# A change to a kernel

A Trainium2 kernel in raw Bass. Each change is traced through the code before it is run; then its result is given, and at the end why.

## The inputs

From the reference program:

~~~python
D_MODEL = 1024
BATCH = 1
SEQ = 512
DEPTH = 1
GRID_W = 64
CTX_LEN = 256
HG_HEADS = 4
HG_HEAD_DIM = 128
HG_WIDTH = HG_HEADS * HG_HEAD_DIM
DN_HEADS = 4
DN_HEAD_DIM = 128
DN_WIDTH = DN_HEADS * DN_HEAD_DIM
MIX_WIDTH = HG_WIDTH + DN_WIDTH
HG_CHUNK = 32
DN_CHUNK = 64
CONV_SIZE = 3
N_GROUPS = 4
EXPERTS_PER_GROUP = 4
N_EXPERTS = N_GROUPS * EXPERTS_PER_GROUP
TOP_K_IN_GROUP = 2
EXPERT_FF = 512
NORM_EPS = 1e-6
IN_SPLITS = [HG_WIDTH] * 5 + [DN_WIDTH] * 4 + [DN_HEADS] * 4
IN_COLS = sum(IN_SPLITS)
DEPTH_2 = 2
HEAD_DIM = 64
ROPE_THETA = 10000.0
Q_BLOCK = 128
EPS = 1e-6
N_MOD = 6
DIFF_HEADS = 4
DIFF_QK_DIM = HEAD_DIM
DIFF_V_DIM = 2 * HEAD_DIM
GQA_Q_HEADS = 8
GQA_KV_HEADS = 2
GQA_GROUP = GQA_Q_HEADS // GQA_KV_HEADS
ATTN_IN = DIFF_HEADS * (4 * DIFF_QK_DIM + DIFF_V_DIM) + (GQA_Q_HEADS + 2 * GQA_KV_HEADS) * HEAD_DIM
ATTN_OUT = DIFF_HEADS * DIFF_V_DIM + GQA_Q_HEADS * HEAD_DIM
SGU_DIM = D_MODEL
SGU_GROUPS = 4
SGU_CHUNK = 128
FFN_DIM = 2816
CONV_W = 3
def setup_inputs(seed=0):
    out = dict(first_inputs(seed))
    for name, value in second_inputs(seed + 1).items():
        if name != "x":
            out[name + "_2"] = value
    return out
def setup_inputs(seed=0):
    import zlib
    import numpy as np
    out = dict(_drawn_inputs(seed))
    spreads = {}
    factors = {'ctx': 3.984,
     'c_ctx': 6.634,
     'norm1_w': 7.722,
     'norm2_w': 6.238,
     'hg_norm_w': 8.0,
     'dn_norm_w': 8.0,
     'b_group': 8.0,
     'b_expert': 29.238,
     'final_norm_w': 2.741,
     'diff_lq1_2': 22.328,
     'diff_lq2_2': 3.477,
     'diff_lk2_2': 2.988,
     'diff_subln_2': 13.068,
     'gqa_q_norm_2': 8.0,
     'gqa_k_norm_2': 8.0,
     'sgu_b_s_2': 7.483,
     'ffn_conv_b_2': 19.026,
     'ffn_norm_2': 3.804,
     'diff_lk1_2': 8.0,
     'sgu_v_norm_2': 6.918}
    for name, (base, spread) in spreads.items():
        noise = np.random.default_rng([zlib.crc32(name.encode()), seed]).standard_normal(out[name].shape)
        drawn = base * np.exp(spread * noise) if base else spread * noise
        out[name] = jnp.asarray(drawn.astype(out[name].dtype))
    for name, factor in factors.items():
        out[name] = (out[name] * factor).astype(out[name].dtype)
    return out
~~~

## The kernel

This version passes the check below. Parts that the changes do not touch are left out, as marked.

~~~python
from contextlib import ExitStack
import concourse.bass as bass
from concourse import mybir
F32 = mybir.dt.float32
U32 = mybir.dt.uint32
ALU = mybir.AluOpType
ACT = mybir.ActivationFunctionType
X = mybir.AxisListType.X
P = 128
D = 1024
KD = D // P
SEQ = 512
CTX = 256
TOK = CTX + SEQ
NC = TOK // P
NX = SEQ // P
NCC = CTX // P
BANK = 512
# ... lines 19 to 21 left out
EPS = 1e-6
# ... lines 23 to 26 left out
N_EXP = 16
FF = 512
FFN = 2816
NF = FFN // P
KV = 1280
def build(nc, ins, out, stop=None, dbg=None, skip=()):
    ctx = ExitStack()
    with ctx:
# ... lines 35 to 41 left out
        xres = sb("xres", [P, NX, D])
        ring = sb("ring", [P, RING, SLOT])
        hT = sb("hT", [P, KD, SEQ])
        hcT = sb("hcT", [P, KD, CTX])
        cols = sb("cols", [P, 7, P])
        levm = sb("levm", [P, LEVELS, 2, P])
        cmask = sb("cmask", [P, 4, P])
        ident = sb("ident", [P, P])
        ones = sb("ones", [P, P])
        gate = sb("gate", [P, 2, D])
        modv = sb("modv", [P, 176])
        stat = sb("stat", [P, 64])
# ... lines 54 to 60 left out
        ps = ctx.enter_context(nc.psum_tensor("ps", [P, 8, BANK], F32))
        def at(off, *shape):
            n = 1
            for k in shape:
                n *= k
            assert off + n <= ARENA, (off, shape)
            v = arena[:, off:off + n]
            names = "abcdef"[:len(shape)]
            if len(shape) == 1:
                return v
            return v.rearrange(f"p ({' '.join(names)}) -> p {' '.join(names)}",
                               **{k: m for k, m in zip(names, shape)})
# ... lines 73 to 82 left out
        def bc(ap, shape, axis):
            return ap.unsqueeze(axis).broadcast_to(shape)
        class Stream:
# ... lines 86 to 111 left out
            def pay(self, step=None):
                if self.owed:
                    (step if step is not None else self.eng.drain()).then_inc(s["chunk_used"], 1)
                    self.owed = False
        class Chain:
            def __init__(self, eng, name):
                self.eng, self.sem, self.n, self.base = eng, s[name], 0, 0
            def mark(self, step):
                step.then_inc(self.sem, 1)
                self.n += 1
                return self.n
            def wait(self, n=None):
                self.eng.wait_ge(self.sem, self.base + (self.n if n is None else n))
            def link(self, step):
                self.mark(step)
                self.wait()
# ... lines 128 to 134 left out
        def meet(eng, who):
            k = meetings[who] = meetings.get(who, 0) + 1
            eng.drain().then_inc(s["stage_done"], 1)
            eng.wait_ge(s["stage_done"], 4 * k)
        w_in = ins["w_in"][0].rearrange("(k p) n -> p k n", p=P)
# ... lines 140 to 146 stand in the diff
        MOE = int(on("moe"))
        rows = at(0, 7, P)
# ... lines 149 to 168 left out
        def sp_consts(sp):
            for t, r, src in ROWS:
                sp.dma_start(rows[r:r + src.shape[0], t, :], src).then_inc(s["rows_in"], 16)
            sp.dma_start(aldt[:, 0, :], ins["dn_a_log"].rearrange("l d h -> l (d h)").broadcast_to([P, 8])).then_inc(s["rows_in"], 16)
            sp.dma_start(aldt[:, 1, :], ins["dn_dt_bias"].rearrange("l d h -> l (d h)").broadcast_to([P, 8])).then_inc(s["rows_in"], 16)
            sp.dma_start(hgw[:, 0, :], ins["hg_norm_w"].broadcast_to([P, P])).then_inc(s["rows_in"], 16)
            sp.dma_start(hgw[:, 1, :], ins["dn_norm_w"].broadcast_to([P, P])).then_inc(s["rows_in"], 16)
# ... lines 176 to 207 left out
        def dve_consts(v, ch):
# ... lines 209 to 211 left out
            v.sem_inc(s["sel_ready"], 1)
# ... lines 213 to 232 left out
        def modcol(j, sec, k, cx=0, n=1):
            if j < 2 and sec < 2:
                o = 64 * j + 16 * sec + 2 * k + cx
            elif j < 2:
                o = 64 * j + 32 + 8 * (sec - 2) + k
            else:
                o = 128 + 8 * sec + k
            return modv[:, o:o + n]
# ... lines 241 to 244 left out
        def sp_mods(W, count):
            n0 = mods["sp"]["done"]
# ... lines 247 to 285 left out
        def act_mod_final(a, n):
# ... lines 287 to 290 left out
            for c in range(4):
                k = 4 * half + c
                last = a.activation(modcol(j, sec, k, 0, two), ps[:, 6 + n % 2, 2 * c:2 * c + two], ACT.Identity,
                                    bias=mod_bias(j, sec, k), scale=mod_norm(j, sec, k) if sec in (1, 4) else 1.0)
# ... lines 295 to 332 left out
        def rstd(v, a_wait, ch, src, n, dim, mul=1.0):
# ... lines 334 to 341 left out
        nidx = {"act": 0, "dve": 0, "pe": 0}
        def act_norm(a, x, T, junk, dst, which, cx, xn, ss):
            n = nidx["act"] = nidx["act"] + 1
            for m in range(T):
                last = a.activation(xn[:, m, :], x[:, m, :], ACT.Square, accum_out=ss[:, m:m + 1])
            last.then_inc(s["sumsq"], 1)
            a.wait_ge(s["mean_ready"], n)
            a.activation(ss[:, 0:T], ss[:, 0:T], ACT.Sqrt).then_inc(s["root"], 1)
            if dst is None:
                return
            for k in range(1, KD, 2):
                a.wait_ge(s["xnT_ps"], KD * (nidx["hT"] if False else tcount["act"]) + k + 1)
                a.activation(dst[:, k, :], ps[:, k, 0:T * P], ACT.Identity,
                             bias=modcol(*which, k, cx), scale=modcol(which[0], which[1] + 1, k, cx))
            tcount["act"] += 1
        tcount = {"act": 0, "dve": 0, "pe": 0}
        def dve_norm(v, ch, x, T, dst, which, cx, xn, ss):
            n = nidx["dve"] = nidx["dve"] + 1
            v.wait_ge(s["sumsq"], n)
            v.tensor_scalar(ss[:, 0:T], ss[:, 0:T], 1.0 / D, EPS, ALU.mult, ALU.add).then_inc(s["mean_ready"], 1)
            v.wait_ge(s["root"], n)
            ch.link(v.reciprocal(ss[:, 0:T], ss[:, 0:T]))
            for m in range(T):
                last = v.tensor_scalar(xn[:, m, :], x[:, m, :], ss[:, m:m + 1], None, ALU.mult)
            last.then_inc(s["xn_ready"], 1)
            if dst is None:
                return
            for k in range(0, KD, 2):
                v.wait_ge(s["xnT_ps"], KD * tcount["dve"] + k + 1)
                v.tensor_scalar(dst[:, k, :], ps[:, k, 0:T * P], modcol(which[0], which[1] + 1, k, cx),
                                modcol(*which, k, cx), ALU.mult, ALU.add)
            tcount["dve"] += 1
        def pe_norm(pe, T, xn):
            n = nidx["pe"] = nidx["pe"] + 1
            pe.wait_ge(s["xn_ready"], n)
            for k in range(KD):
                for m in range(T):
                    last = pe.transpose(ps[:, k, m * P:(m + 1) * P], xn[:, m, k * P:(k + 1) * P], ident[:, :])
                last.then_inc(s["xnT_ps"], 1)
        cres = at(8192, NCC, D)
        xn_buf = at(0, NX, D)
        njunk = at(12288, D)
# ... lines 384 to 868 left out
        def dve_dn(v, ch, p):
# ... lines 870 to 919 left out
            v.tensor_scalar(dss, dss, EPS, None, ALU.add).then_inc(s["stage_mean"], 1)
# ... lines 921 to 923 left out
            v.tensor_tensor(qk, qk, bc(dss, [P, 20, P], 2), ALU.mult).then_inc(s["qk_normed"], 1)
# ... lines 925 to 977 left out
            for c in range(NX):
# ... lines 979 to 987 left out
                v.tensor_tensor(o_sb[:, c, 512 + p * CW:512 + (p + 1) * CW].rearrange("p (h x) -> p h x", h=2),
                                zb[:, 0:2, :], ps[:, b + 1, 0:2 * P].rearrange("p (h x) -> p h x", h=2), ALU.add).then_inc(s["do_out"], 1)
# ... lines 990 to 1015 left out
        def pe_out(pe, W):
# ... lines 1017 to 1019 left out
            for q in range(4):
                w = W.take(KD)
                for m in range(NX):
# ... lines 1023 to 1025 left out
                    for k in range(KD):
                        last = pe.matmul(ps[:, u % 8, 0:CW], hT[:, k, m * P:(m + 1) * P], w[:, k, :],
                                         start=(k == 0), stop=(k == KD - 1))
                        if k == 0:
# ... lines 1030 to 1036 stand in the diff
            v.wait_ge(s["gate_out"], n + 1)
            for u in range(16):
# ... lines 1039 to 1045 left out
        def pool_out(g, tmp):
            n = tally["pool"]["out"]
            for u in range(16):
# ... lines 1049 to 1051 left out
                g.tensor_tensor(x, x, tmp[:, u % TP, :], ALU.add).then_inc(s["added"], 1)
# ... lines 1053 to 1060 left out
        def act_wout(a):
            gate_rows_out(a, 0, lambda o, x: a.activation(o, x, ACT.Copy))
            a.wait_ge(s["stage_mean"], 3)
            a.activation(hss, hss, ACT.Sqrt).then_inc(s["stage_root"], 1)
            a.wait_ge(s["srcT_ready"], 1)
            for m in range(NX):
                a.dma_start(xres[:, m, :], ins["x"][0, m * P:(m + 1) * P, :]).then_inc(s["x_back"], 16)
            act_transpose_out(a)
        def dve_wout(v, ch):
# ... lines 1070 to 1072 left out
            v.tensor_scalar(hss, hss, 1.0 / P, EPS, ALU.mult, ALU.add).then_inc(s["stage_mean"], 1)
# ... lines 1074 to 1077 left out
            for b in range(2):
                for m in range(NX):
                    o = o_sb[:, m, b * 512:(b + 1) * 512].rearrange("p (h x) -> p h x", x=P)
                    last = v.tensor_tensor(o, o, bc(hgw[:, b, :], [P, 4, P], 1), ALU.mult)
# ... lines 1082 to 1084 left out
        def pe_wout(pe, W):
            pe_gate_rows(pe, 0)
# ... lines 1087 to 1096 stand in the diff
        N_PAIR = 2 * SEQ
        ITEMS = N_PAIR // P + N_EXP - 1
        mo = Place(5120)
        aT = mo(4, P)
        sg = mo(4, P)
# ... lines 1102 to 1104 left out
        yg = mo(2, NX, D)
# ... lines 1106 to 1109 left out
        both = mo(NX, N_EXP)
        rank = mo(NX, N_EXP)
        tmp_e = mo(2, NX, N_EXP)
        slot = mo(2, NX)
        wgt = mo(2, NX)
        n_e = mo(N_EXP)
# ... lines 1116 to 1122 stand in the diff
        items_in = moe_in.rearrange("(n p) d -> n p d", p=P)
        items_out = moe_out.rearrange("(n p) d -> n p d", p=P)
# ... lines 1125 to 1127 left out
                sp.dma_start(items_in[n], zeros).then_inc(s["items_zeroed"], 16)
        def sp_router(sp):
# ... lines 1130 to 1137 stand in the diff
            sp.wait_ge(s["item_experts"], 1)
            with sp.Fori(0, ITEMS) as i:
                W.loop(i, RING)
                e = sp.value_load(etab[0:1, bass.ds(i, 1)], min_val=0, max_val=N_EXP - 1)
# ... lines 1142 to 1148 left out
                sp.wait_ge(s["item_pe"], i * 4 + 1)
                sp.dma_start(xt, items_in[bass.ds(i + 1, 1), :, :].rearrange("a p d -> p (a d)")).then_inc(s["xt_in"], 16)
            W.end(ITEMS)
        def pe_moe(pe, W):
            pe_norm(pe, NX, xn_buf)
# ... lines 1154 to 1182 stand in the diff
                pe.wait_ge(s["item_act"], i * 2 + 1)
                for t in range(2):
                    for c in range(2):
                        w = W.take(4)
                        for k in range(4):
                            for f in range(4):
# ... lines 1189 to 1191 left out
                                if k == 0 and f == 0:
                                    W.pay(last)
                        if c == 0:
                            W.done()
# ... lines 1196 to 1202 stand in the diff
                    if c:
                        pe.wait_ge(s["item_dve"], i * 3 + 3)
                    for k in range(2):
                        for half in range(2):
                            last = pe.matmul(ps[:, 2 + half, :], aT[:, 2 * c + k, :], w[:, k, half * 512:(half + 1) * 512],
                                             start=(c == 0 and k == 0), stop=(c == 1 and k == 1))
                            if k == 0 and half == 0:
                                W.pay(last)
                    if c == 0:
# ... lines 1212 to 1226 stand in the diff
                                        bias=modcol(0, 3, k), scale=modcol(0, 4, k))
                return last
            a.dma_start(items_out[ITEMS], xn_buf[:, 0, :]).then_inc(s["item_out"], 16)
            a.wait_ge(s["item_pe"], 1)
            modulated().then_inc(s["item_act"], 1)
            with a.Fori(0, ITEMS) as i:
                a.wait_ge(s["item_pe"], i * 4 + 2)
                a.activation(sg, ps[:, 0, :].rearrange("p (j t) -> p j t", j=4), ACT.Silu).then_inc(s["item_act"], 1)
                a.wait_ge(s["item_pe"], i * 4 + 4)
# ... lines 1236 to 1241 stand in the diff
            ch.link(v.tensor_tensor(pre[:, :, 2:3], pre[:, :, 1:2], eq[:, :, 1:2], ALU.add))
            ch.link(v.tensor_tensor(pre[:, :, 3:4], pre[:, :, 2:3], eq[:, :, 2:3], ALU.add))
            ch.link(v.tensor_scalar(pre, pre, 0.0, None, ALU.is_equal))
            ch.link(v.tensor_tensor(dst, eq, pre, ALU.mult))
# ... lines 1246 to 1253 stand in the diff
            v.tensor_tensor(dg, G, mx[:, :, 0:1].broadcast_to(b4), ALU.subtract).then_inc(s["router_exp"], 1)
            first_of(v, ch, og, eq, pre)
            v.wait_ge(s["router_act"], 1)
            ch.link(v.reduce_sum(gw[:, :, 0:1], dg, axis=X))
            ch.link(v.reciprocal(gw[:, :, 0:1], gw[:, :, 0:1]))
# ... lines 1259 to 1273 left out
            for j, o in enumerate((o1, o2)):
                ch.mark(v.tensor_copy(wgt[:, j, :], mm[:, :, 1 + j]))
                ch.mark(v.tensor_tensor(sel[:, j].rearrange("p m (g e) -> p m g e", g=4), bc(og, [P, NX, 4, 4], 3),
                                        bc(o, [P, NX, 4, 4], 2), ALU.mult))
# ... lines 1278 to 1286 stand in the diff
                                               op0=ALU.is_gt, op1=ALU.add))
            ch.link(v.tensor_copy(c_e[:, 1, :], c_e[:, 0, :]))
            cur, d = 1, 1
            while d < N_EXP:
# ... lines 1291 to 1300 left out
            ch.link(v.scalar_tensor_tensor(out=rank, in0=bc(c_e[:, 0, :], [P, NX, N_EXP], 1), scalar=thr[:, 1:2],
                                           in1=rank, op0=ALU.mult, op1=ALU.add))
            for j in range(2):
                ch.mark(v.tensor_tensor(tmp_e[:, j], sel[:, j], rank, ALU.mult))
            ch.wait()
            for j in range(2):
# ... lines 1307 to 1312 stand in the diff
            dve_router(v, ch)
            def modulated():
                for k in range(4):
                    last = v.tensor_scalar(xg[:, k, :], ps[:, 4, k * P:(k + 1) * P], modcol(0, 4, k),
                                           modcol(0, 3, k), ALU.mult, ALU.add)
                return last
            v.wait_ge(s["item_pe"], 1)
            modulated().then_inc(s["item_dve"], 1)
            with v.Fori(0, ITEMS) as i:
                v.wait_ge(s["item_pe"], i * 4 + 3)
                v.wait_ge(s["item_act"], i * 2 + 2)
                v.tensor_tensor(aT, sg, ps[:, 1, :].rearrange("p (j t) -> p j t", j=4), ALU.mult).then_inc(s["item_dve"], 1)
                v.wait_ge(s["item_pe"], i * 4 + 4)
                modulated().then_inc(s["item_dve"], 1)
                v.wait_ge(s["item_pe"], i * 4 + 5)
                v.wait_ge(s["item_out"], i * 16 + 16)
                for half in range(2):
# ... lines 1330 to 1342 stand in the diff
            g.wait_ge(s["xn_ready"], 3)
            g.wait_ge(s["slots_ready"], 1)
            for m in range(NX):
                for j in range(2):
                    g.indirect_dma_start(out=rows, out_offset=bass.IndirectOffsetOnAxis(ap=slot_i[:, j, m:m + 1], axis=0),
                                         in_=xn_buf[:, m, :], in_offset=None).then_inc(s["tokens_sent"], 16)
            g.wait_ge(s["item_out"], 16 * (ITEMS + 1))
            for m in range(NX):
# ... lines 1351 to 1359 stand in the diff
        def dve_final(v, ch, i):
            n = nidx["dve"] = nidx["dve"] + 1
            ss = stat[:, 0:4]
            v.wait_ge(s["sumsq"], n)
# ... lines 1364 to 1370 stand in the diff
                last.then_inc(s["final_ready"], 1)
# ... lines 1372 to 1413 left out
            return 512 + P * h if h < 4 else 1536
# ... lines 1415 to 1421 stand in the diff
            sp.dma_start(qkw[:, 0, :], ins["gqa_q_norm_2"].broadcast_to([P, HD])).then_inc(s["attn_in"], 16)
            sp.dma_start(qkw[:, 1, :], ins["gqa_k_norm_2"].broadcast_to([P, HD])).then_inc(s["attn_in"], 16)
            sp.dma_start(subw[:, :], ins["diff_subln_2"].broadcast_to([P, P])).then_inc(s["attn_in"], 16)
# ... lines 1425 to 1468 left out
        def act_aproj(a):
            u = 0
            for i, (q, kind, off) in enumerate(APIECES):
                for m in atiles(kind):
# ... lines 1473 to 1493 left out
                    if i in (5, 6, 7) and u == AENDS[i - 1] + 1:
                        a.wait_ge(s["stage_mean"], KB + i - 5)
                        a.activation(norm_ss(i - 1), norm_ss(i - 1), ACT.Sqrt).then_inc(s["stage_root"], 1)
# ... lines 1497 to 1513 left out
        def head_norm(v, ch, i, parts, w):
            ss, o = norm_ss(i), 0
# ... lines 1516 to 1522 left out
            v.tensor_scalar(ss, ss, 1.0 / HD, EPS, ALU.mult, ALU.add).then_inc(s["stage_mean"], 1)
# ... lines 1524 to 1536 left out
        def dve_aproj(v, ch):
# ... lines 1538 to 1540 left out
            v.reduce_sum(lams[:, 0:2], l4[:, :, 0, :], axis=X).then_inc(s["stage_mean"], 1)
# ... lines 1542 to 1620 left out
        def act_attn(a):
            for u in range(AU + 1):
                if u < AU:
                    if u >= 2:
                        a.wait_ge(s["pt_ps"], u - 1)
                    for q in range(2):
                        a.wait_ge(s["negmax"], 2 * u + q + 1)
                        a.activation(Pm[u % 2][:, q, :], ps[:, 2 * q:2 * q + 2, :].rearrange("p a b -> p (a b)")[:, 0:TOK],
                                     ACT.Exp, bias=asm[:, u % 4, q:q + 1],
                                     accum_out=asm[:, u % 4, 4 + q:5 + q]).then_inc(s["exp_done"], 1)
# ... lines 1631 to 1640 left out
        def dve_attn(v, ch):
            for u in range(AU + 2):
                if u < AU:
                    t = asm[:, u % 4, :]
                    v.wait_ge(s["score2_ps"], u + 1)
                    for q in range(2):
                        v.reduce_max(t[:, q:q + 1], ps[:, 2 * q:2 * q + 2, :].rearrange("p a b -> p (a b)")[:, 0:TOK],
                                     axis=X, negate=True).then_inc(s["negmax"], 1)
# ... lines 1649 to 1711 left out
        NPAIR = NF // 2
# ... lines 1713 to 1722 left out
        def pe_ffn(pe, W, l):
# ... lines 1724 to 1726 left out
            n0 = 4 * NPAIR * l
# ... lines 1728 to 1762 left out
        def act_ffn(a, ch, l):
            act_norm(a, xres, NX, njunk, hT, (1 + l, 3), 0, xn_buf, stat[:, 0:4])
            a.drain().then_inc(s["h2_act"], 1)
            n0 = 4 * NPAIR * l
            for f, (j, kind) in enumerate(ffn_units()):
# ... lines 1768 to 1772 left out
                a.activation(z, ps[:, f % 8, :], ACT.Identity, bias=col(4 + 2 * l, 2 * NF + t),
                             scale=col(3 + 2 * l, 2 * NF + t)).then_inc(s["mid_tap"], 1)
# ... lines 1775 to 1780 left out
        def dve_ffn(v, ch, l):
            dve_norm(v, ch, xres, NX, hT, (1 + l, 3), 0, xn_buf, stat[:, 0:4])
            v.drain().then_inc(s["h2_dve"], 1)
            n0 = 4 * NPAIR * l
            for f, (j, kind) in enumerate(ffn_units()):
                z = (zu if kind else zg)[:, j % NZ, :]
                t = j + NF * kind
                v.wait_ge(s["mid_tap"], n0 + f + 1)
                ch.link(v.scalar_tensor_tensor(out=z[:, 1:SEQ], in0=ps[:, f % 8, 0:SEQ - 1], scalar=col(3 + 2 * l, t),
                                               in1=z[:, 1:SEQ], op0=ALU.mult, op1=ALU.add))
                v.scalar_tensor_tensor(out=z[:, 0:SEQ - 1], in0=ps[:, f % 8, 1:SEQ], scalar=col(4 + 2 * l, t),
                                       in1=z[:, 0:SEQ - 1], op0=ALU.mult, op1=ALU.add).then_inc(s["conv_out"], 1)
# ... lines 1793 to 1800 left out
        def pool_ffn(g, l):
            n0 = 4 * NPAIR * l
            for j in range(NF):
                g.wait_ge(s["zg_silu"], NF * l + j + 1)
                g.wait_ge(s["conv_out"], n0 + 4 * (j // 2) + 3 + j % 2)
                g.tensor_tensor(fa[:, j, :], zg[:, j % NZ, :], zu[:, j % NZ, :], ALU.mult).then_inc(s["fa_ready"], 1)
            for u in range(8):
# ... lines 1808 to 1810 left out
                g.tensor_tensor(x, x, ftmp[:, m, :], ALU.add).then_inc(s["fadded"], 1)
# ... lines 1812 to 1818 left out
        def sp_sgu(sp, W):
# ... lines 1820 to 1822 left out
            sp.wait_ge(s["stage_done"], 4 * (STAGES.index("norm3") + 1 - len(skip)))
            sp.dma_start(ws[:, :, :], ins["sgu_w_s_2"][0].rearrange("g p q -> p g q")).then_inc(s["sgu_in"], 16)
            sp.dma_start(vw[:, :], ins["sgu_v_norm_2"].broadcast_to([P, D])).then_inc(s["sgu_in"], 16)
# ... lines 1826 to 1851 left out
        def act_sgu(a):
# ... lines 1853 to 1861 left out
            a.activation(stat[:, 0:4], stat[:, 0:4], ACT.Sqrt).then_inc(s["stage_root"], 1)
        def dve_sgu(v, ch):
# ... lines 1864 to 1866 left out
            v.tensor_scalar(stat[:, 0:4], stat[:, 0:4], 1.0 / D, EPS, ALU.mult, ALU.add).then_inc(s["stage_mean"], 1)
# ... lines 1868 to 1883 left out
        def _(sp):
            W = Stream(sp)
            sp_consts(sp)
            for m in range(NX):
                sp.dma_start(xres[:, m, :], ins["x"][0, m * P:(m + 1) * P, :]).then_inc(s["x_in"], 16)
# ... lines 1889 to 1910 left out
            if on("sgu"):
                sp_sgu(sp, W)
            if on("sguout"):
                sp_out(W, ins["sgu_w_out_2"][0])
            if on("ffn1"):
# ... lines 1916 to 1922 stand in the diff
                sp.wait_ge(s["stage_done"], 4 * (upto - len(skip)))
                nd = {"hg0": 256, "hg1": 512}.get(stop, 1024)
                n0 = 512 if "hg0" in skip and stop in ("dn0", "dn1") else 0
                sp.dma_start(dbg["arena"].rearrange("p (a b) -> p a b", b=1024)[:, :, n0:nd], at(0, 4, 1024)[:, :, n0:nd]).then_inc(s["out_sent"], 16)
                sp.dma_start(dbg["hT"], hT[:, :, :]).then_inc(s["out_sent"], 16)
                sp.dma_start(dbg["hcT"], hcT[:, :, :]).then_inc(s["out_sent"], 16)
                sp.dma_start(dbg["xres"][:, :, n0:], xres[:, :, n0:]).then_inc(s["out_sent"], 16)
                sp.wait_ge(s["out_sent"], 64)
        @block.tensor
        def _(pe):
# ... lines 1933 to 1940 left out
            if on("norm1"):
                pe_norm(pe, NX, xn_buf)
                pe.wait_ge(s["hT_out"], 1)
                pe.wait_ge(s["hT_out2"], 1)
# ... lines 1945 to 1954 left out
            if on("wout"):
                pe_wout(pe, W)
# ... lines 1957 to 1968 stand in the diff
                meet(pe, "pe")
            if on("attn"):
                pe_attn(pe)
                meet(pe, "pe")
            if on("awout"):
# ... lines 1974 to 1998 left out
        def _(a):
            ch = Chain(a, "act_steps")
            meet(a, "act")
            if on("mod1"):
                for m in range(NCC):
                    a.dma_start(cres[:, m, :], ins["ctx"][0, m * P:(m + 1) * P, :]).then_inc(s["ctx_in"], 16)
# ... lines 2005 to 2007 left out
            if on("norm1"):
                a.wait_ge(s["x_in"], 64)
                act_norm(a, xres, NX, njunk, hT, (0, 0), 0, xn_buf, stat[:, 0:4])
                a.drain().then_inc(s["hT_out"], 1)
                a.wait_ge(s["ctx_in"], 32)
# ... lines 2013 to 2022 left out
            if on("wout"):
                act_wout(a)
# ... lines 2025 to 2039 stand in the diff
                meet(a, "act")
            if on("attn"):
                act_attn(a)
                meet(a, "act")
            if on("awout"):
# ... lines 2045 to 2065 left out
        def _(v):
# ... lines 2067 to 2071 left out
            if on("norm1"):
                v.wait_ge(s["x_in"], 64)
                dve_norm(v, ch, xres, NX, hT, (0, 0), 0, xn_buf, stat[:, 0:4])
                v.drain().then_inc(s["hT_out2"], 1)
                v.wait_ge(s["ctx_in"], 32)
# ... lines 2077 to 2086 left out
            if on("wout"):
                dve_wout(v, ch)
# ... lines 2089 to 2101 stand in the diff
                meet(v, "dve")
            if on("attn"):
                dve_attn(v, ch)
                meet(v, "dve")
            if on("awout"):
# ... lines 2107 to 2125 left out
            if on("final"):
                v.sem_inc(s["x_done"], 1)
# ... lines 2128 to 2130 left out
        def _(g):
# ... lines 2132 to 2149 left out
            if on("wout"):
                pool_wout(g)
                meet(g, "pool")
# ... lines 2153 to 2161 stand in the diff
            if on("attn"):
                pass
                meet(g, "pool")
            if on("awout"):
# ... lines 2166 to 2200 left out
    arrays, ins = {}, {}
# ... lines 2202 to 2204 left out
        ins[name] = nc.dram_tensor("in_" + name, a.shape, mybir.dt.from_np(a.dtype), kind="ExternalInput").ap()
# ... lines 2206 to 2209 left out
~~~

## The check

Each version is built for the chip and then run in the instruction-level simulator with its race detector on. The run must end, and the outputs must be finite and agree with the reference within bounds. A version can fail by a data race, a semaphore race, a deadlock, NaN or inf, wrong values, a read of memory that it has not written, or a refusal by the build. The simulator fills memory that was never written with NaN and refuses most reads of bytes that still belong to an earlier tile.

## Change 1, to the kernel above

~~~diff
--- before.py
+++ after.py
@@ -140,7 +140,7 @@
         def cols_of(w, c0, n=CW):
             return w[:, :, c0:c0 + n]
         HGQ, HGI, HGG, HGF, HGB, DNQ, DNK, DNV, DNZ = (512 * j for j in range(9))
-        STAGES = ["consts", "mod1", "norm1", "hg0", "hg1", "dn0", "dn1", "wout", "moe", "norm2", "proj", "attn", "awout", "ffn0", "norm3", "sgu", "sguout", "ffn1", "final"]
+        STAGES = ["consts", "mod1", "norm1", "hg0", "hg1", "dn0", "dn1", "wout", "moe", "proj", "attn", "awout", "ffn0", "norm3", "sgu", "sguout", "ffn1", "final"]
         upto = len(STAGES) if stop is None else STAGES.index(stop) + 1
         def on(name):
             return STAGES.index(name) < upto and name not in skip
@@ -1030,7 +1030,6 @@
                             W.pay(last)
                     last.then_inc(s["out_ps"], 1)
                 W.done()
-            W.pay()
             tally["pe"]["out"] = n + 1
         def dve_out(v, tmp):
             n = tally["dve"]["out"]
@@ -1087,10 +1086,9 @@
             pe_transpose_in(pe, o_sb, NX)
             pe_out(pe, W)
         def pool_wout(g):
+            g.memset(wr, 0.0)
             g.wait_ge(s["x_back"], 64)
             pool_out(g, wo_tmp)
-        wr = at(4096, KD, 20)
-        br = at(4096 + 160, 20)
         lg = at(4300, NX, 20)
         rt = at(4500, 12, NX, 4)
         re4 = at(4700, NX, 4, 4)
@@ -1116,7 +1114,14 @@
         c_e = mo(3, N_EXP)
         item_e = mo(ITEMS, N_EXP)
         item_f = mo(ITEMS)
+        wr = mo(KD, 32)
+        br = mo(20)
+        sel20 = mo(20)
+        rpart = mo(BANK)
+        tot = mo(2, NX, N_EXP)
         assert mo.off <= ARENA
+        c2 = yg[:, 0, 0:2]
+        xn2 = yg[:, 0, 2:4]
         zeros = at(22064, D)
         moe_in = nc.dram_tensor("moe_in", [(ITEMS + 1) * P, D], F32).ap()
         moe_out = nc.dram_tensor("moe_out", [(ITEMS + 1) * P, D], F32).ap()
@@ -1130,8 +1135,8 @@
             sp.wait_ge(s["stage_done"], 4 * (STAGES.index("wout") + 1 - len(skip)))
             sp.dma_start(wr[:, :, 0:4], ins["w_group"][0].rearrange("(k p) n -> p k n", p=P)).then_inc(s["router_in"], 16)
             sp.dma_start(wr[:, :, 4:20], ins["w_expert"][0].rearrange("(k p) n -> p k n", p=P)).then_inc(s["router_in"], 16)
-            sp.dma_start(br[0:1, 0:4], ins["b_group"]).then_inc(s["router_in"], 16)
-            sp.dma_start(br[0:1, 4:20], ins["b_expert"]).then_inc(s["router_in"], 16)
+            sp.dma_start(br[:, 0:4], ins["b_group"].broadcast_to([P, 4])).then_inc(s["router_in"], 16)
+            sp.dma_start(br[:, 4:20], ins["b_expert"].broadcast_to([P, 16])).then_inc(s["router_in"], 16)
         def sp_moe(sp, W):
             sp.wait_ge(s["tokens_sent"], 16 * 2 * NX)
             sp.dma_start(xt, items_in[0]).then_inc(s["xt_in"], 16)
@@ -1154,29 +1159,36 @@
             pe.wait_ge(s["router_in"], 64)
             pe.wait_ge(s["h2_act"], 1)
             pe.wait_ge(s["h2_dve"], 1)
+            for c in range(2):
+                for g in range(4):
+                    pe.matmul(ps[32 * g:32 * g + 32, 0, :], wr[:, 4 * c + g, :], hT[:, 4 * c + g, :],
+                              start=(c == 0), stop=(c == 1), tile_position=(0, 32 * g))
+            pe.matmul(ps[:, 1, 128:256], ones[:, :], cmask[:, 3, :], start=True, stop=True).then_inc(s["router_ps"], 1)
+            pe.wait_ge(s["router_part"], 1)
+            pe.wait_ge(s["sel_ready"], 2)
             for m in range(NX):
-                o = ps[:, 0, m * 20:(m + 1) * 20]
-                for k in range(KD):
-                    pe.matmul(o, hT[:, k, m * P:(m + 1) * P], wr[:, k, :], start=(k == 0), stop=False)
-                last = pe.matmul(o, ones[0:1, :], br[0:1, :], start=False, stop=True)
-            pe.matmul(ps[:, 1, 128:256], ones[:, :], cmask[:, 3, :], start=True, stop=True).then_inc(s["router_ps"], 1)
+                last = pe.matmul(ps[:, 2, m * 20:(m + 1) * 20], rpart[:, m * P:(m + 1) * P], sel20, start=True, stop=True)
+            last.then_inc(s["router_ps"], 1)
             pe.wait_ge(s["router_dve"], 1)
-            for m in range(NX):
-                o = ps[:, 2, m * N_EXP:(m + 1) * N_EXP]
-                for b in range(m):
-                    pe.matmul(o, ones[:, :], both[:, b, :], start=(b == 0), stop=False)
-                pe.matmul(o, cmask[:, 3, :], both[:, m, :], start=(m == 0), stop=True)
-            for m in range(NX):
-                last = pe.matmul(ps[:, 2, NX * N_EXP:(NX + 1) * N_EXP], ones[:, :], both[:, m, :],
-                                 start=(m == 0), stop=(m == NX - 1))
-            last.then_inc(s["router_ps"], 1)
-            def turn_tokens():
+            both2 = both.rearrange("p m e -> p (m e)")
+            pe.matmul(ps[:, 3, 0:64], cmask[:, 3, :], both2, start=True, stop=True)
+            pe.matmul(ps[:, 3, 64:128], ones[:, :], both2, start=True, stop=True).then_inc(s["router_ps"], 1)
+            pe.wait_ge(s["tail_xn"], 1)
+            pe.wait_ge(s["slots_ready"], 1)
+            for k in range(KD):
+                for m in range(NCC):
+                    last = pe.transpose(ps[:, CB[k // 2], (k % 2) * CTX + m * P:(k % 2) * CTX + (m + 1) * P],
+                                        xn2[:, m, k * P:(k + 1) * P], ident[:, :])
+                last.then_inc(s["xnT_ps"], 1)
+            def turn_tokens(inside):
                 for k in range(KD):
                     last = pe.transpose(ps[:, 4 + k // 4, (k % 4) * P:(k % 4 + 1) * P], xt[:, k * P:(k + 1) * P], ident[:, :])
-                    W.pay(last)
+                    if inside:
+                        W.pay(last)
                 return last
+            assert W.owed
             pe.wait_ge(s["xt_in"], 16)
-            turn_tokens().then_inc(s["item_pe"], 1)
+            turn_tokens(False).then_inc(s["item_pe"], 1)
             pe.wait_ge(s["item_dve"], 1)
             with pe.Fori(0, ITEMS) as i:
                 W.loop(i, RING)
@@ -1196,7 +1208,7 @@
                     last.then_inc(s["item_pe"], 1)
                     W.done()
                 pe.wait_ge(s["xt_in"], i * 16 + 32)
-                turn_tokens().then_inc(s["item_pe"], 1)
+                turn_tokens(True).then_inc(s["item_pe"], 1)
                 pe.wait_ge(s["item_dve"], i * 3 + 2)
                 for c in range(2):
                     w = W.take(2)
@@ -1212,15 +1224,43 @@
                         W.done()
                 last.then_inc(s["item_pe"], 1)
                 W.done()
-                W.pay()
             W.end(ITEMS)
+            for m in range(NX):
+                pe.wait_ge(s["tail_xn"], 2 + m)
+                for k in range(KD):
+                    last = pe.transpose(ps[:, 2 * m + k // 4, (k % 4) * P:(k % 4 + 1) * P], xn_buf[:, m, k * P:(k + 1) * P], ident[:, :])
+                    if k % 4 == 3:
+                        last.then_inc(s["xnT_ps"], 1)
+        CB = [6, 7, 2, 3]
         def act_moe(a):
             act_norm(a, xres, NX, njunk, hT, (0, 3), 0, xn_buf, stat[:, 0:4])
             a.drain().then_inc(s["h2_act"], 1)
+            for m in range(NCC):
+                a.dma_start(c2[:, m, :], ins["ctx_2"][0, m * P:(m + 1) * P, :]).then_inc(s["ctx_in"], 16)
+            a.dma_start(gate[:, 0, :], ins["final_norm_w"].rearrange("(a n) -> a n", a=1).broadcast_to([P, D])).then_inc(s["fw_in"], 16)
+            a.wait_ge(s["router_ps"], 1)
+            a.activation(rpart, ps[:, 0, :], ACT.Copy).then_inc(s["router_part"], 1)
             a.wait_ge(s["router_exp"], 1)
             a.activation(rt[:, 3], rt[:, 3], ACT.Exp).then_inc(s["router_act"], 1)
             a.wait_ge(s["router_exp"], 2)
             a.activation(rt[:, 9, :, 0:1], rt[:, 9, :, 0:1], ACT.Exp).then_inc(s["router_act"], 1)
+            a.wait_ge(s["ctx_in"], 64)
+            n = nidx["act"] = nidx["act"] + 1
+            css = stat[:, 4:6]
+            for m in range(NCC):
+                last = a.activation(xn2[:, m, :], c2[:, m, :], ACT.Square, accum_out=css[:, m:m + 1])
+            last.then_inc(s["sumsq"], 1)
+            a.wait_ge(s["mean_ready"], n)
+            a.activation(css, css, ACT.Sqrt).then_inc(s["root"], 1)
+            a.wait_ge(s["tail_fin"], 1)
+            for m in range(NCC):
+                last = a.activation(xn2[:, m, :], c2[:, m, :], ACT.Copy, scale=css[:, m:m + 1])
+            last.then_inc(s["tail_xn"], 1)
+            for k in range(KD):
+                a.wait_ge(s["xnT_ps"], KD * tcount["act"] + k + 1)
+                a.activation(hcT[:, k, :], ps[:, CB[k // 2], (k % 2) * CTX:(k % 2 + 1) * CTX], ACT.Identity,
+                             bias=modcol(1, 0, k, 1), scale=modcol(1, 1, k, 1))
+            tcount["act"] += 1
             def modulated():
                 for k in range(4, KD):
                     last = a.activation(xg[:, k, :], ps[:, 5, (k - 4) * P:(k - 3) * P], ACT.Identity,
@@ -1236,6 +1276,79 @@
                 modulated().then_inc(s["item_act"], 1)
                 a.wait_ge(s["item_dve"], i * 3 + 4)
                 a.dma_start(items_out[bass.ds(i, 1), :, :].rearrange("a p d -> p (a d)"), ysb).then_inc(s["item_out"], 16)
+            act_tail(a)
+        ss1, ss2 = stat[:, 0:4], stat[:, 8:12]
+        def tail_first(m):
+            return 2 * m if m == 0 else 2 * m - 1
+        def tail_second(m):
+            return min(2 * m + 2, 2 * NX - 1)
+        def act_tail(a):
+            n0 = nidx["act"]
+            for i in range(NX + 3):
+                if 1 <= i <= NX:
+                    m = i - 1
+                    a.wait_ge(s["mean_ready"], n0 + tail_first(m) + 1)
+                    a.activation(ss1[:, m:m + 1], ss1[:, m:m + 1], ACT.Sqrt).then_inc(s["root"], 1)
+                if 2 <= i <= NX + 1:
+                    m = i - 2
+                    a.wait_ge(s["mean_ready"], n0 + tail_second(m) + 1)
+                    a.activation(ss2[:, m:m + 1], ss2[:, m:m + 1], ACT.Sqrt).then_inc(s["root"], 1)
+                if i < NX:
+                    a.wait_ge(s["x_done"], i + 1)
+                    a.activation(xn_buf[:, i, :], xres[:, i, :], ACT.Square, accum_out=ss1[:, i:i + 1]).then_inc(s["sumsq"], 1)
+                if 1 <= i <= NX:
+                    m = i - 1
+                    a.wait_ge(s["tail_fin"], 1 + tail_first(m) + 1)
+                    a.activation(xn_buf[:, m, :], xres[:, m, :], ACT.Square, accum_out=ss2[:, m:m + 1]).then_inc(s["sumsq"], 1)
+                if 2 <= i <= NX + 1:
+                    m = i - 2
+                    a.wait_ge(s["tail_fin"], 1 + tail_second(m) + 1)
+                    a.activation(xn_buf[:, m, :], xres[:, m, :], ACT.Copy, scale=ss2[:, m:m + 1]).then_inc(s["tail_xn"], 1)
+                if i >= 3:
+                    m = i - 3
+                    a.wait_ge(s["xnT_ps"], KD * tcount["act"] + 2 * m + 2)
+                    for k in range(4, KD):
+                        a.activation(hT[:, k, m * P:(m + 1) * P], ps[:, 2 * m + 1, (k - 4) * P:(k - 3) * P], ACT.Identity,
+                                     bias=modcol(1, 0, k), scale=modcol(1, 1, k))
+            nidx["act"] = n0 + 2 * NX
+            tcount["act"] += 1
+        def dve_tail(v, ch):
+            n0 = nidx["dve"]
+            def mean(ss, m, e):
+                v.wait_ge(s["sumsq"], n0 + e + 1)
+                v.tensor_scalar(ss[:, m:m + 1], ss[:, m:m + 1], 1.0 / D, EPS, ALU.mult, ALU.add).then_inc(s["mean_ready"], 1)
+            for i in range(NX + 3):
+                if i < NX:
+                    m = i
+                    v.wait_ge(s[f"y_back{m}"], 32)
+                    ch.link(v.scalar_tensor_tensor(out=xres[:, m, :], in0=yg[:, 0, m, :], scalar=wgt[:, 0, m:m + 1],
+                                                   in1=xres[:, m, :], op0=ALU.mult, op1=ALU.add))
+                    v.scalar_tensor_tensor(out=xres[:, m, :], in0=yg[:, 1, m, :], scalar=wgt[:, 1, m:m + 1],
+                                           in1=xres[:, m, :], op0=ALU.mult, op1=ALU.add).then_inc(s["x_done"], 1)
+                if 1 <= i <= NX:
+                    mean(ss1, i - 1, tail_first(i - 1))
+                if 2 <= i <= NX + 1:
+                    mean(ss2, i - 2, tail_second(i - 2))
+                if 1 <= i <= NX:
+                    m = i - 1
+                    v.wait_ge(s["root"], n0 + tail_first(m) + 1)
+                    ch.link(v.reciprocal(ss1[:, m:m + 1], ss1[:, m:m + 1]))
+                    if m == 0:
+                        v.wait_ge(s["fw_in"], 16)
+                    v.scalar_tensor_tensor(out=xres[:, m, :], in0=xres[:, m, :], scalar=ss1[:, m:m + 1], in1=gate[:, 0, :],
+                                           op0=ALU.mult, op1=ALU.mult).then_inc(s["tail_fin"], 1)
+                if 2 <= i <= NX + 1:
+                    m = i - 2
+                    v.wait_ge(s["root"], n0 + tail_second(m) + 1)
+                    v.reciprocal(ss2[:, m:m + 1], ss2[:, m:m + 1]).then_inc(s["tail_fin"], 1)
+                if i >= 3:
+                    m = i - 3
+                    v.wait_ge(s["xnT_ps"], KD * tcount["dve"] + 2 * m + 1)
+                    for k in range(4):
+                        v.tensor_scalar(hT[:, k, m * P:(m + 1) * P], ps[:, 2 * m, k * P:(k + 1) * P], modcol(1, 1, k),
+                                        modcol(1, 0, k), ALU.mult, ALU.add)
+            nidx["dve"] = n0 + 2 * NX
+            tcount["dve"] += 1
         def first_of(v, ch, dst, eq, pre):
             ch.mark(v.memset(pre[:, :, 0:1], 0.0))
             ch.link(v.tensor_copy(pre[:, :, 1:2], eq[:, :, 0:1]))
@@ -1246,8 +1359,10 @@
         def dve_router(v, ch):
             G, E = lg[:, :, 0:4], lg[:, :, 4:20].rearrange("p m (g e) -> p m g e", g=4)
             mx, eq, og, dg, gw, ei, o1, o2, e2, mm, w4, pre = (rt[:, j] for j in range(12))
-            v.wait_ge(s["router_ps"], 1)
-            ch.link(v.tensor_copy(lg[:, :, :], ps[:, 0, 0:80].rearrange("p (m n) -> p m n", n=20)))
+            v.reduce_sum(sel20, ident[:, :].rearrange("p (g r) -> p r g", g=4)[:, 0:20, :], axis=X).then_inc(s["sel_ready"], 1)
+            v.wait_ge(s["router_ps"], 2)
+            v.wait_ge(s["router_in"], 64)
+            ch.link(v.tensor_tensor(lg[:, :, :], ps[:, 2, 0:80].rearrange("p (m n) -> p m n", n=20), bc(br, [P, NX, 20], 1), ALU.add))
             b4 = [P, NX, 4]
             ch.link(v.reduce_max(mx[:, :, 0:1], G, axis=X))
             ch.link(v.tensor_tensor(eq, G, mx[:, :, 0:1].broadcast_to(b4), ALU.is_equal))
@@ -1278,9 +1393,15 @@
             ch.wait()
             v.tensor_tensor(both, sel[:, 0], sel[:, 1], ALU.add).then_inc(s["router_dve"], 1)
             ch.mark(v.tensor_copy(iota, ps[:, 1, 128:256]))
-            v.wait_ge(s["router_ps"], 2)
-            ch.mark(v.tensor_copy(rank, ps[:, 2, 0:NX * N_EXP].rearrange("p (m e) -> p m e", m=NX)))
-            ch.link(v.tensor_copy(n_e, ps[:, 2, NX * N_EXP:(NX + 1) * N_EXP]))
+            v.wait_ge(s["router_ps"], 3)
+            r = ps[:, 3, 0:64].rearrange("p (m e) -> p m e", m=NX)
+            ch.link(v.tensor_copy(tot[:, 0], ps[:, 3, 64:128].rearrange("p (m e) -> p m e", m=NX)))
+            ch.link(v.tensor_tensor(tot[:, 1, 2, :], tot[:, 0, 0, :], tot[:, 0, 1, :], ALU.add))
+            ch.link(v.tensor_tensor(tot[:, 1, 3, :], tot[:, 1, 2, :], tot[:, 0, 2, :], ALU.add))
+            ch.mark(v.tensor_tensor(n_e, tot[:, 1, 3, :], tot[:, 0, 3, :], ALU.add))
+            ch.mark(v.tensor_copy(rank[:, 0, :], r[:, 0, :]))
+            ch.mark(v.tensor_tensor(rank[:, 1, :], r[:, 1, :], tot[:, 0, 0, :], ALU.add))
+            ch.link(v.tensor_tensor(rank[:, 2:4, :], r[:, 2:4, :], tot[:, 1, 2:4, :], ALU.add))
             ch.link(v.tensor_scalar(c_e[:, 0, :], n_e, 0.0, None, ALU.is_gt))
             for k in range(1, SEQ // P):
                 ch.link(v.scalar_tensor_tensor(out=c_e[:, 0, :], in0=n_e, scalar=thr[:, k:k + 1], in1=c_e[:, 0, :],
@@ -1307,6 +1428,13 @@
                 ch.mark(v.reduce_sum(slot[:, j, :], tmp_e[:, j], axis=X))
             ch.wait()
             v.tensor_copy(slot_i, slot).then_inc(s["slots_ready"], 1)
+            n = nidx["dve"] = nidx["dve"] + 1
+            css = stat[:, 4:6]
+            v.wait_ge(s["sumsq"], n)
+            v.tensor_scalar(css, css, 1.0 / D, EPS, ALU.mult, ALU.add).then_inc(s["mean_ready"], 1)
+            v.wait_ge(s["root"], n)
+            v.reciprocal(css, css).then_inc(s["tail_fin"], 1)
+            tcount["dve"] += 1
         def dve_moe(v, ch):
             dve_norm(v, ch, xres, NX, hT, (0, 3), 0, xn_buf, stat[:, 0:4])
             v.drain().then_inc(s["h2_dve"], 1)
@@ -1330,13 +1458,7 @@
                     last = v.tensor_tensor(ysb[:, half * 512:(half + 1) * 512], ps[:, 2 + half, :],
                                            gate[:, 1, half * 512:(half + 1) * 512], ALU.mult)
                 last.then_inc(s["item_dve"], 1)
-            v.wait_ge(s["y_back"], 16 * 2 * NX)
-            for m in range(NX):
-                ch.link(v.scalar_tensor_tensor(out=xres[:, m, :], in0=yg[:, 0, m, :], scalar=wgt[:, 0, m:m + 1],
-                                               in1=xres[:, m, :], op0=ALU.mult, op1=ALU.add))
-                last = v.scalar_tensor_tensor(out=xres[:, m, :], in0=yg[:, 1, m, :], scalar=wgt[:, 1, m:m + 1],
-                                              in1=xres[:, m, :], op0=ALU.mult, op1=ALU.add)
-            last.then_inc(s["x_done"], 1)
+            dve_tail(v, ch)
         def pool_moe(g):
             rows = moe_in[:, :]
             g.wait_ge(s["items_zeroed"], 16 * (ITEMS + 1))
@@ -1351,9 +1473,9 @@
                 for j in range(2):
                     g.indirect_dma_start(out=yg[:, j, m, :], out_offset=None, in_=moe_out[:, :],
                                          in_offset=bass.IndirectOffsetOnAxis(ap=slot_i[:, j, m:m + 1], axis=0)
-                                         ).then_inc(s["y_back"], 16)
+                                         ).then_inc(s[f"y_back{m}"], 16)
         def act_final(a, i, w):
-            a.wait_ge(s["x_done"], (MOE if i else 0) + 1)
+            a.wait_ge(s["x_done"], NX + 1)
             for r in range(1):
                 a.dma_start(gate[:, 0, :], w.rearrange("(a n) -> a n", a=1).broadcast_to([P, D])).then_inc(s["fw_in"], 16)
             act_norm(a, xres, NX, njunk, None, None, 0, xn_buf, stat[:, 0:4])
@@ -1364,7 +1486,7 @@
             v.tensor_scalar(ss, ss, 1.0 / D, EPS, ALU.mult, ALU.add).then_inc(s["mean_ready"], 1)
             v.wait_ge(s["root"], n)
             ch.link(v.reciprocal(ss, ss))
-            v.wait_ge(s["fw_in"], 16 * ((MOE if i else 0) + 1))
+            v.wait_ge(s["fw_in"], 32)
             for m in range(NX):
                 last = v.scalar_tensor_tensor(out=xres[:, m, :], in0=xres[:, m, :], scalar=ss[:, m:m + 1], in1=gate[:, 0, :],
                                               op0=ALU.mult, op1=ALU.mult)
@@ -1415,7 +1537,7 @@
         def sp_proj(sp, W):
             for i in range(RING):
                 W.load(cols_of(AW, APIECES[i][0] * CW))
-            sp.wait_ge(s["stage_done"], 4 * (STAGES.index("norm2") + 1 - len(skip)))
+            sp.wait_ge(s["stage_done"], 4 * (STAGES.index("moe") + 1 - len(skip)))
             sp.dma_start(cs[:, :, :, :], ins["rope"].rearrange("a (m p) f -> p a m f", p=P)).then_inc(s["attn_in"], 16)
             for j, n in enumerate(("diff_lq1_2", "diff_lk1_2", "diff_lq2_2", "diff_lk2_2")):
                 sp.dma_start(lamv[:, j, :], ins[n].broadcast_to([P, HD])).then_inc(s["attn_in"], 16)
@@ -1916,7 +2038,7 @@
                 sp_ffn(W, 1)
             if on("final"):
                 for m in range(NX):
-                    sp.wait_ge(s["final_ready"], 4 * MOE + 1 + m)
+                    sp.wait_ge(s["final_ready"], 1 + m)
                     sp.dma_start(out[0, m * P:(m + 1) * P, :], xres[:, m, :]).then_inc(s["y_out"], 16)
                 sp.wait_ge(s["y_out"], 64)
             if dbg is not None:
@@ -1957,12 +2079,6 @@
                 meet(pe, "pe")
             if on("moe"):
                 pe_moe(pe, W)
-                meet(pe, "pe")
-            if on("norm2"):
-                pe_norm(pe, NX, xn_buf)
-                pe.wait_ge(s["hT_out"], 2)
-                pe.wait_ge(s["hT_out2"], 2)
-                pe_norm(pe, NCC, xn_buf)
                 meet(pe, "pe")
             if on("proj"):
                 pe_aproj(pe, W)
@@ -2025,15 +2141,6 @@
                 meet(a, "act")
             if on("moe"):
                 act_moe(a)
-                act_final(a, 0, ins["final_norm_w"])
-                meet(a, "act")
-            if on("norm2"):
-                for m in range(NCC):
-                    a.dma_start(cres[:, m, :], ins["ctx_2"][0, m * P:(m + 1) * P, :]).then_inc(s["ctx_in"], 16)
-                act_norm(a, xres, NX, njunk, hT, (1, 0), 0, xn_buf, stat[:, 0:4])
-                a.drain().then_inc(s["hT_out"], 1)
-                a.wait_ge(s["ctx_in"], 64)
-                act_norm(a, cres, NCC, njunk, hcT, (1, 0), 1, xn_buf, stat[:, 4:6])
                 meet(a, "act")
             if on("proj"):
                 act_aproj(a)
@@ -2089,13 +2196,6 @@
                 meet(v, "dve")
             if on("moe"):
                 dve_moe(v, ch)
-                dve_final(v, ch, 0)
-                meet(v, "dve")
-            if on("norm2"):
-                dve_norm(v, ch, xres, NX, hT, (1, 0), 0, xn_buf, stat[:, 0:4])
-                v.drain().then_inc(s["hT_out2"], 1)
-                v.wait_ge(s["ctx_in"], 64)
-                dve_norm(v, ch, cres, NCC, hcT, (1, 0), 1, xn_buf, stat[:, 4:6])
                 meet(v, "dve")
             if on("proj"):
                 dve_aproj(v, ch)
@@ -2153,9 +2253,6 @@
             if on("moe"):
                 pool_moe(g)
                 meet(g, "pool")
-            if on("norm2"):
-                pass
-                meet(g, "pool")
             if on("proj"):
                 pass
                 meet(g, "pool")
~~~

### Trace

1. Hunks in order.
- STAGES loses "norm2".
- `pe_out` loses its final `W.pay()`.
- Pool memsets `wr` in wout; `wr`, `br` move into `mo`, joined by `sel20`, `rpart`, `tot`; `c2`, `xn2` alias `yg[:, 0]`.
- `br` is broadcast over 128 partitions.
- `pe_moe`: column-tiled router in bank 0, fold in bank 2, counts in bank 3, context transposes in banks 6, 7, 2, 3, then a tail of token transposes in banks 0 to 7.
- `act_moe` takes the context norm and `act_tail`; `dve_tail` is added; `dve_router` adds the bias and forms rank from `tot`.
- `y_back` splits in four; `x_done`, `fw_in`, `final_ready` thresholds change; norm2 blocks go.

2. Stage counts. "norm2" and its `meet` go from all four engines. `sp_proj` now waits on index("moe")+1 = 9 meetings, 36; the rest index the same list. Consistent.

3. Space. `mo` starts at 5120 and grows by 256+20+20+512+128 = 936 elements. The visible members end well below 22064, though some are unprinted; the total cannot be formed. `assert mo.off <= ARENA` guards the arena end.

4. Does the memset of `wr` meet wout data? The placement of `wo_tmp` is not printed, so nothing is concluded there. The memset precedes the Pool's meet, and `sp_router` waits for the wout meeting before loading columns 0 to 19, so those accesses are ordered. Columns 20 to 31 stay zero.

5. Stream debt. After `pe_out`, `W.owed` is true, which the assert requires. In the loop, `if k == 0 and f == 0: W.pay(last)` pays on the first chunk: trip 0 pays the last wout chunk, trip 1 pays trip 0's last. `turn_tokens(True)` pays the t=1, c=1 chunk; the down projection pays its c=0 chunk at c=1, and its last stays owed. Entry and exit states agree, so the body is right on trips 0, 11 and 22. The pre-loop transposes use `False`, keeping the debt. Could SP starve? A load needs a chunk RING earlier; the debt lags by one and is paid at the latest by the following chunk's first matmul. `sp_proj` issues its RING loads before its stage wait, and the first proj matmul needs only the first of them. `pe_aproj`'s pay line is left out.

6. Router matmuls. For g = 0..3 output partitions are 32g..32g+31, column tile (0, 32g), M = 32, K = 128. Do four starts in one bank destroy one another? The Trainium skill's PSUM page says a `first_mm` clear covers only the bank × written quadrants and that different quadrants are independent; c=1 therefore accumulates onto its own c=0. All 128 partitions × 512 columns are written.

7. ACT copies bank 0 to `rpart` after `router_ps` 1, carried by the later ones matmul into bank 1; matmuls complete in program order, so bank 0 has landed. PE waits `router_part` 1 and `sel_ready` 2 (one from `dve_consts`, one from the new reduce). `sel20[p, r]` is 1 where p % 32 == r for r < 20, so the fold adds the four groups. Each of the four bank-2 outputs is a single start/stop product, so cleared bits do no harm.

8. Bias: `router_in` reaches 64 with four DMAs, and DVE waits 64 before reading `br`. One PSUM input, one SBUF: legal. Rank: `tot[:,0]` holds per-block totals t0..t3; `tot[:,1,2]` = t0+t1, `tot[:,1,3]` = t0+t1+t2, `n_e` adds t3. Rank blocks receive 0, t0, t0+t1, t0+t1+t2. Each dependent read follows a `ch.link`. This equals the former prefix sum.

9. Context norm. `ctx_in` is 32 from norm1 plus 32. `sumsq`, `mean_ready` and `root` use n = 4 on both engines (norm1 twice, moe once, then this). ACT waits `tail_fin` 1 for the reciprocal and raises `tail_xn` 1. PE writes banks 2 and 3 only after `slots_ready`, past the DVE reads of them. `xnT_ps` stands at 24; ACT waits 24+k+1. The next users of banks 0 to 3 wait `item_act` 1, raised after the `hcT` reads in ACT order, a strict FIFO.

10. `c2`/`xn2` against the gathers into `yg`: Pool waits all 24 `item_out` DMAs, issued by ACT after `hcT`, which needed PE's transposes. Closed. Gate row 0 is free after wout's meeting; MoE reads row 1, and the tail's first use waits `fw_in` 16.

11. Tail run by hand. ACT's `sumsq` order: s1(0), s1(1), s2(0), s1(2), s2(1), s1(3), s2(2), s2(3), events 0 to 7. `tail_first` gives 0, 1, 3, 5; `tail_second` gives 2, 4, 6, and min(8,7)=7. DVE takes means in the same order: trip 1 event 0, trip 2 events 1, 2, trip 3 events 3, 4, trip 4 events 5, 6, trip 5 event 7. Roots and `tail_fin` (offset 1) follow it too.

12. Deadlock? DVE trip 1 raises `x_done` 2 and mean 0, then waits root 0; ACT trip 1 does that root first, then squares block 1, waits `tail_fin` 2 and raises event 2. DVE trip 2 needs events 1 and 2, both then available. ACT trip 2 next needs means 1 and 2, which DVE issues before its root waits. Trip 4 has no new block; trips 5 and 6 finish normalization and transposes. No cycle.

13. Tail data. `xres[m]` is rescaled by DVE after s1(m) has finished (through mean and root), and ACT rereads after `tail_fin`. `xn_buf` is overwritten only after `y_back`, hence after the items_out DMA from it and after all token scatters. Block m transposes go to banks 2m and 2m+1; bank 2m is read by DVE at `xnT_ps` 32+2m+1, bank 2m+1 by ACT at 32+2m+2. The loop's last readers of banks 0 to 5 lie before `tail_xn` 2 in the chain. `hT` has no reader then.

14. Later counts: `xnT_ps` totals 40 with `tcount` 5 on both engines; `xn_ready` totals 3, matching three `pe_norm` calls. `x_done` is 4, plus 1 at final, meeting NX+1. `fw_in` is 32 at final; `final_ready` starts at 1+m since the earlier `dve_final` is gone. `y_back{m}` gets 2×16 = 32.

15. New semaphore names (`router_part`, `tail_xn`, `tail_fin`, `y_back0..3`) are made in lines left out that the diff does not touch; the creation rule cannot be judged from here. `ACT.Copy` with a `[P,1]` scale fits the operands the Trainium skill lists for an ACTIVATE.

16. Forecast: every printed producer, wait and bank hand-off balances. The riskiest new access is the gather over `xn2` in `yg`, closed by `g.wait_ge(s["item_out"], 16 * (ITEMS + 1))`. Residual risk lies in the unprinted scratch layout and stream code. A pass is expected.

Verdict before the run: it passes the check (chance of passing: 77 in 100).

### Result

The version failed with a data race.

~~~text
PsumBankConflict: PSUM bank conflict (core 0): Activation READ(ps) and the earlier PE WRITE(ps) both use PSUM bank 6, partitions 0-31, and nothing orders them: the earlier instruction is PE instruction #2911 and engine Activation is only synchronized with PE instructions through #2909.
Prior Instruction I-4289 :  PE Matmult out=[dt.float32@ps_set+3456:[[4096, 128], [1, 128]]] in=[dt.float32@ident_set:[[128, 128], [1, 128]], dt.float32@arena_set+12416:[[24064, 128], [1, 128]]] start_tensor_calc=True stop_tensor_calc=True is_transpose=True tile_size=(128, 128) tile_position=(0, 0)  update:S[xnT_ps]++1
Current Instruction I-8766 : ACT Activation wait:S[xnT_ps]>=25 out=[dt.float32@hcT_set:[[2048, 128], [1, 256]]] in=[dt.float32@ps_set+3072:[[4096, 128], [1, 256]], dt.float32@modv_set+65:[[176, 128], [1, 1]], dt.float32@modv_set+81:[[176, 128], [1, 1]], 0] func=ActivationFunctionType.Identity 
~~~

## Trying a fix

The message says that the ACT read behind xnT_ps>=25 and the last PE transpose write meet in bank 6 with no order between them. In `act_moe`, `tcount["act"]` is 3, so 25 is the wait for k = 0. The read starts at 3072, the start of bank 6. PE's out offset 3456 is 3072 + 256 + 128, which is k = 1, m = 1. The new `CB[k // 2]` layout packs two k blocks into one bank, while the added wait `KD * tcount["act"] + k + 1` still frees one block at a time. Disjoint columns do not help, since a bank is shared per quadrant. One repair is to hold both reads of a bank until its odd block has landed: 26, 28, 30, 32. PE needs nothing from these reads before then. The tail raises `xnT_ps` once per whole bank and is sound.

~~~diff
--- before.py
+++ after.py
@@ -1258,5 +1258,5 @@
             last.then_inc(s["tail_xn"], 1)
             for k in range(KD):
-                a.wait_ge(s["xnT_ps"], KD * tcount["act"] + k + 1)
+                a.wait_ge(s["xnT_ps"], KD * tcount["act"] + 2 * (k // 2) + 2)
                 a.activation(hcT[:, k, :], ps[:, CB[k // 2], (k % 2) * CTX:(k % 2 + 1) * CTX], ACT.Identity,
                              bias=modcol(1, 0, k, 1), scale=modcol(1, 1, k, 1))
~~~

Each even k now waits for the odd transpose group of its bank, and PE's next group goes to another bank, so no write meets these reads. PE raises all eight counts without waiting on these ACT reads, so no cycle arises, and the largest wait stays 32. The remaining risk is a second fault that this one hid: the item loop, the gathers over `xn2`, the tail's event order, or the stream debt carried into the unprinted part of `pe_aproj`. The printed counts balance, so a pass is likelier than not. Chance of passing: 80 in 100.

The patched version passed the check.

The run confirms that waits of 26, 28, 30 and 32 order the context reads after both slices of each bank. The patched version was not run on a chip. The patch cures the fault. Raising `xnT_ps` once per filled bank, as the tail does, would also serve if the context waits and every later count were changed with it.

## Why change 1 failed

The deciding rule, in the message and in the Trainium skill's PSUM page, goes by bank and 32-partition quadrant, not by column. A chip is exposed too: that page reports TensorE writes against ScalarE reads at disjoint columns of one bank and quadrant raising `PSUM_COLLISION`, with readers mostly getting wrong data. This kernel was not run on one.

Before the change, `act_norm` read `ps[:, k, 0:T * P]`, one bank per k, so the same `+ k + 1` wait was safe.

The trace in hindsight. Step 9 went wrong. It wrote "ACT waits 24+k+1" and then checked only the "next users of banks 0 to 3". It took an increment for slice k as permission to read that slice, without asking what PE writes next in the same bank. Evaluating `CB[k // 2]` for k = 0 and k = 1 would have shown it.

Step 6 had cited the bank-by-quadrant rule for `has_written` bits, but the collision rule of the same page was never applied to the new packing. Step 13 looked at whole banks in the tail, where `if k % 4 == 3` increments once per filled bank. Step 16's "every printed producer, wait and bank hand-off balances" was therefore false, and it named the gather over `xn2` in `yg` as the riskiest access instead of this one.

The recounts in steps 11, 12 and 14 hold.

To carry over. When a change packs two separately signalled slices into one PSUM bank, check that every write to that bank in the reader's quadrants is ordered before or after the read, not just the writes to its own columns. Either the reader waits for the other slice's writes, as here, or those writes wait for the read.
